# A change to a kernel

A Trainium2 kernel in Tile for eight cores. Each change is traced through the code before it is run; then its result is given, and at the end why.

## The inputs

From the reference program:

~~~python
D_MODEL = 1024
BATCH = 1
SEQ = 256
DEPTH = 2
N_MIXERS = 2
N_EVEN = (DEPTH + 1) // 2
N_ODD = DEPTH // 2
NORM_EPS = 1e-6
RWKV_HEAD_DIM = 64
RWKV_HEADS = D_MODEL // RWKV_HEAD_DIM
LORA_DECAY = 64
LORA_AAA = 64
LORA_MV = 32
LORA_GATE = 160
LNX_EPS = 64e-5
N_SHIFT_MIX = 6
S5_GROUP = 16
S5_GROUPS = D_MODEL // S5_GROUP
S5_STATE = 64
S5_DT_MIN = 1e-3
S5_DT_MAX = 1e-1
S5_EIG_MAX = -1e-4
D_FF = 2816
N_EXPERTS = 8
TOP_K = 2
D_EXPERT = 3584
MOE_BLOCK = 256
kernel_name = 'rwkv7_s5_moe_hybrid'
~~~

The reference program's inputs, by name, type and shape, before any split over the cores:

~~~text
x: bfloat16 [1, 256, 1024]
norm_mix: bfloat16 [2, 1024]
norm_ffn: bfloat16 [2, 1024]
final_norm: bfloat16 [1024]
rwkv_mu: bfloat16 [1, 6, 1024]
rwkv_w_rkv: bfloat16 [1, 3, 1024, 1024]
rwkv_w0: bfloat16 [1, 1024]
rwkv_w1: bfloat16 [1, 1024, 64]
rwkv_w2: bfloat16 [1, 64, 1024]
rwkv_a0: bfloat16 [1, 1024]
rwkv_a1: bfloat16 [1, 1024, 64]
rwkv_a2: bfloat16 [1, 64, 1024]
rwkv_g1: bfloat16 [1, 1024, 160]
rwkv_g2: bfloat16 [1, 160, 1024]
rwkv_k_k: bfloat16 [1, 1024]
rwkv_k_a: bfloat16 [1, 1024]
rwkv_r_k: bfloat16 [1, 16, 64]
rwkv_lnx_w: bfloat16 [1, 1024]
rwkv_lnx_b: bfloat16 [1, 1024]
rwkv_w_o: bfloat16 [1, 1024, 1024]
rwkv_v0: bfloat16 [0, 1024]
rwkv_v1: bfloat16 [0, 1024, 32]
rwkv_v2: bfloat16 [0, 32, 1024]
s5_lam_re: bfloat16 [1, 64, 64]
s5_lam_im: bfloat16 [1, 64, 64]
s5_log_step: bfloat16 [1, 64]
s5_b_re: bfloat16 [1, 64, 64, 16]
s5_b_im: bfloat16 [1, 64, 64, 16]
s5_c_re: bfloat16 [1, 64, 16, 64]
s5_c_im: bfloat16 [1, 64, 16, 64]
s5_d: bfloat16 [1, 1024]
s5_w_glu: bfloat16 [1, 1024, 2048]
s5_b_glu: bfloat16 [1, 2048]
ffn_gate: bfloat16 [1, 1024, 2816]
ffn_up: bfloat16 [1, 1024, 2816]
ffn_down: bfloat16 [1, 2816, 1024]
moe_router: bfloat16 [1, 1024, 8]
moe_gate: bfloat16 [1, 8, 1024, 3584]
moe_up: bfloat16 [1, 8, 1024, 3584]
moe_down: bfloat16 [1, 8, 3584, 1024]
~~~

## The kernel

This version passes the check below. Parts that the changes do not touch are left out, as marked.

~~~python
import math
from contextlib import ExitStack
import numpy as np
import ml_dtypes
import concourse.bass as bass
from concourse import mybir
A = mybir.ActivationFunctionType
O = mybir.AluOpType
X = mybir.AxisListType.X
BF = mybir.dt.bfloat16
F16 = mybir.dt.float16
F32 = mybir.dt.float32
CORES = ("core_a", "core_b", "hbm")
P, T, D, KD = 128, 256, 1024, 8
FS = 352
FE, NF = 3584, 28
L, NCH = 8, 32
SDEC = 0.5 * math.exp(-0.5)
GROUP = [list(range(8))]
def input_shard_spec():
    last = (None, None, CORES)
    mid = (None, CORES, None)
# ... lines 23 to 53 left out
def _const_f32():
    t = np.arange(T)
    m9 = np.repeat(np.arange(9), 4)
    c32 = np.tile(np.arange(NCH), 4)
    parts = {
        "rst": (t % 64 != 0).astype(np.float32),
        "m9": m9, "c8": L * c32,
        "cnz": np.tile(np.arange(NCH) != 0, 8),
# ... lines 62 to 69 left out
def kernel(tc, ins, outs):
    nc = tc.nc
    V, S, G, PE, SP = nc.vector, nc.scalar, nc.gpsimd, nc.tensor, nc.sync
    x, out = ins["x"], outs[0]
    st = ExitStack()
    with st:
        TOTAL = 206 * 1024
# ... lines 77 to 79 left out
        FIN = 12
        def ct(shape, dt=F32, name="t", to=None, fr=None, top=False):
            lo = ph[0] if fr is None else fr
            hi = max(lo, ph[0] if to is None else to)
            n = 2 if dt in (BF, F16) else 4
            for d_ in shape[1:]:
                n *= d_
            n = (n + 31) // 32 * 32
            busy = sorted((o, o + m) for o, m, a, b in live if a <= hi and lo <= b)
            cands = [0] + [e for _, e in busy] if not top else [TOTAL - n * (i_ + 1) for i_ in range(21)]
            for o in cands:
                if o >= 0 and o + n <= TOTAL and all(o + n <= a or b <= o for a, b in busy):
                    live.append((o, n, lo, hi))
                    return cp.tile(shape, dt, name=name, tag=f"{name}_{len(live)}", offset=o)
            raise ValueError(f"no room for {name} {n} in phases {lo}..{hi} {[(a_, b_-a_) for a_, b_ in busy]} {live}")
        ps = st.enter_context(tc.psum_pool(name="ps", bufs=8))
        def bank(dt=F32):
            return ps.tile([P, 512 if dt == F32 else 1024], dt, tag="b", name="b")
        def mm(o, l, r, start=True, stop=True):
            if l.dtype == F32:
                l = l.bitcast(mybir.dt.float32r)
            if r.dtype == F32:
                r = r.bitcast(mybir.dt.float32r)
            return PE.matmul(o, l, r, start=start, stop=stop, skip_group_check=True)
        def tr(o, i_, idn):
            if i_.dtype == F32:
                o, i_, idn = (a_.bitcast(mybir.dt.float32r) for a_ in (o, i_, idn))
            PE.transpose(o, i_, idn)
        pid = SP.partition_id()
        pid = SP.snap(pid)
# ... lines 110 to 112 left out
        cb = ct([P, cb_np.shape[1]], BF, "cb", to=FIN)
        id16 = ct([P, P], F16, "id16", to=FIN)
        epst = ct([P, 4], F32, "epst", to=FIN)
        pidf = ct([P, 1], F32, "pidf", to=FIN)
# ... lines 117 to 122 left out
        def C(k):
            o, n = cbo[k]
            return cb[:, o:o + n]
        def CF(k):
            o, n = cfo[k]
            return cf[:, o:o + n]
        def gate(dma, inst):
            tc.add_manual_dep(dma.ins, inst.ins.name, mybir.DependencyInfo(mybir.DependencyClass.Sync, mybir.DependencyReason.DATA), reason="keep the DMA queues free for an exchange")
        ident = C("ident")
        id32 = ct([P, P], F32, "id32", to=1)
        wz2 = ct([P, T], BF, "wz2", to=FIN)
        V.memset(wz2[:], 0.0)
        blk32, one128 = ct([P, P], F32, "blk32", to=1), ct([P, P], F32, "one128", to=4)
        for i, v_ in enumerate((1e-6, 64e-5, 8.5 * math.log(2.0), 1.0)):
            V.memset(epst[:, i:i + 1], v_)
        eps6, epsl, lnb, one1 = (epst[:, i:i + 1] for i in range(4))
        NCK = 7
        gch, uch, dch = [None] * NCK, [None] * NCK, [None] * NCK
        halves = [(c, u, h_) for c in range(NCK) for u in range(2) for h_ in range(2)]
        def load_next(n, after=None):
            while n > 0:
                c, u, h_ = halves.pop(0)
                lst, nm = (uch, "moe_up") if u else (gch, "moe_gate")
                w_ = 512
                if h_ == 0:
                    lst[c] = ct([P, KD, 512], BF, f"{'gu'[u]}{c}", 12, top=True)
                    if n >= 2:
                        halves.pop(0)
                    else:
                        w_ = 256
                else:
                    w_ = 256
                n -= w_ // 256
                o_ = 256 * h_
                d_ = SP.dma_start(out=lst[c][:, :, o_:o_ + w_], in_=ins[nm][0, 0].rearrange("(k p) f -> p k f", p=P)[:, :, 512 * c + o_:512 * c + o_ + w_])
                if after is not None:
                    gate(d_, after)
                    after = None
        def load_d(c):
            dch[c] = ct([P, 4, D], BF, f"d{c}", 12, fr=6, top=True)
            SP.dma_start(out=dch[c][:], in_=ins["moe_down"][0, 0].rearrange("(f p) d -> p f d", p=P)[:, 4 * c:4 * c + 4, :])
        pk = "(p k) n -> p k n"
        xt = ct([P, 2, D], BF, "xt")
        gb = ct([P, D], BF, "gb")
        vr, vr2 = ct([16, P], BF, "vr"), ct([25, P], BF, "vr2", to=1)
        muv = ct([P, 6, 8], BF, "muv")
        la = ct([P, KD, P], BF, "la")
        wr, wv = ct([P, 2, KD, P], BF, "wr", to=0.5), ct([P, KD, 160], BF, "wv", to=0.5)
        lg = ct([P, KD, P], BF, "lg", to=1)
        wa2 = ct([P, 2, P], BF, "wa2", to=0)
        ct5 = lambda shape, dt, name, to=3: ct(shape, dt, name, to, fr=0)
        WS = ct5([P, 4, 2, 8, P], F16, "WS", 4)
        V.memset(wa2[:], 0.0)
        nio = cbo["mm"][0]
        G.memset(one128[:], 1.0)
        S.preload_act_table_set("natural_log_exp_and_others")
        S.dma_start(out=gb[:], in_=ins["norm_mix"][0:1, :].broadcast_to([P, D]))
        G.dma_start(out=vr[4:8, :], in_=ins["s5_lam_re"][0].rearrange("(q a) p -> q (a p)", a=2))
        G.dma_start(out=vr[8:12, :], in_=ins["s5_lam_im"][0].rearrange("(q a) p -> q (a p)", a=2))
        G.dma_start(out=vr[0:1, :], in_=ins["rwkv_w0"][0:1, :])
        G.dma_start(out=vr[1:2, :], in_=ins["rwkv_a0"][0:1, :])
        bpb = ct5([P, 2, 4, 2, 16], F16, "bpb")
        CA = ct5([P, 2, 9, P], F16, "CA", 4)
        BA = ct5([P, 2, 8, P], F16, "BA")
        KT = ct5([P, 8, P], F16, "KT", 4)
        for t_ in (WS[:, 2:4], BA[:], bpb[:]):
            G.memset(t_.bitcast(F32), 0.0)
        SP.dma_start(out=xt[:, 0, :], in_=x[0, 0:P, :])
        SP.dma_start(out=xt[:, 1, :], in_=x[0, P:2 * P, :])
        SP.dma_start(out=cb[:, 0:nio], in_=cbd[:, 0:nio])
        with nc.allow_non_contiguous_dma(reason="small vectors"):
            SP.dma_start(out=vr[12:16, :].rearrange("q (a p) -> q a p", a=2), in_=ins["s5_log_step"][0].rearrange("(q a o) -> q a o", a=2, o=1).broadcast_to([4, 2, 64]))
            SP.dma_start(out=vr[2:3, :], in_=ins["rwkv_k_k"][0:1, :])
            SP.dma_start(out=vr[3:4, :], in_=ins["rwkv_k_a"][0:1, :])
            SP.dma_start(out=muv[:], in_=ins["rwkv_mu"][0].rearrange("m (p k) -> p m k", p=P))
        SP.dma_start(out=la[:, :, 0:64], in_=ins["rwkv_w1"][0].rearrange(pk, p=P))
        SP.dma_start(out=la[:, :, 64:128], in_=ins["rwkv_a1"][0].rearrange(pk, p=P))
# ... lines 200 to 209 left out
        fd = ct([P, 3, D], BF, "fd", to=3)
        load_next(2)
        SP.dma_start(out=vr2[0:16, :], in_=ins["norm_ffn"][:, :].rearrange("m (k p) -> (m k) p", p=P))
        for i, nm in enumerate(("rwkv_r_k", "rwkv_lnx_w", "rwkv_lnx_b", "s5_d")):
            src = ins[nm][0:1, :] if nm != "rwkv_r_k" else ins[nm][0].rearrange("h (o n) -> o (h n)", o=1)
            SP.dma_start(out=vr2[16 + i:17 + i, :], in_=src)
        SP.dma_start(out=vr2[22:23, :], in_=ins["norm_mix"][1:2, bass.ds(pid * P, P)])
        load_next(2)
        SP.dma_start(out=vr2[20:22, :], in_=ins["s5_b_glu"][0].rearrange("(h c) -> h c", h=2)[:, bass.ds(pid * P, P)])
        SP.dma_start(out=vr2[24:25, :], in_=ins["norm_ffn"][0:1, bass.ds(pid * P, P)])
# ... lines 220 to 232 left out
            SP.dma_start(out=cnat[:, i, :], in_=ins[nm][0].rearrange("g c p -> (g c) p"))
        wo = ct([P, KD, P], BF, "wo", to=2)
        SP.dma_start(out=wo[:], in_=ins["rwkv_w_o"][0].rearrange("(k p) n -> p k n", p=P))
        SP.dma_start(out=fu[:], in_=ins["ffn_up"][0].rearrange("(k p) f -> p k f", p=P))
        SP.dma_start(out=fd[:, 0:2, :], in_=ins["ffn_down"][0, 0:256, :].rearrange("(k p) d -> p k d", p=P))
        SP.dma_start(out=fd[0:96, 2, :], in_=ins["ffn_down"][0, 256:352, :])
        rt = ct([P, 8], BF, "rt", to=5)
        SP.dma_start(out=rt[:], in_=ins["moe_router"][0])
        SP.dma_start(out=pidf[:], in_=e8d[0:1, bass.ds(pid, 1)].broadcast_to([P, 1]))
        load_next(5)
        wz = ct([P, 512], BF, "wz")
        hnT = ct([P, KD, T + 2], F16, "hnT", to=1)
        bkt = ct([P, 2, 2, 2, P], F32, "bkt", to=1)
        V.memset(wz[:], 0.0)
        V.memset(hnT[:, :, 0:2], 0.0)
        V.memset(WS[:, 0:2], 0.0)
        mreg = ExitStack()
        mreg.enter_context(tc.manual_schedule(engines={mybir.EngineType.PE, mybir.EngineType.DVE}))
        bw = bank()
        for i in range(8):
# ... lines 253 to 259 left out
        xx = ct([P, KD, T], F16, "xx", to=1)
        tp = [bank(F16), bank(F16), bank(F16)]
        for h in range(2):
            S.activation((jun2 if h else junk)[:], xt[:, h, :], A.Square, accum_out=ssx[:, h:h + 1])
            S.activation(rsx[:, h:h + 1], ssx[:, h:h + 1], A.Ln, bias=eps6, scale=1.0 / D)
            S.activation(rsx[:, h:h + 1], rsx[:, h:h + 1], A.Exp, scale=-0.5)
        def norm_in(h):
            V.tensor_scalar(xn[:, h, :], xg_[:, h, :], rsx[:, h:h + 1], None, O.mult)
            xv_ = xn[:, h, :].rearrange("p (c k) -> p k c", k=KD)
            for k in range(KD):
                t_ = tp[0] if h == 0 else tp[1 + k // 4]
                PE.transpose(t_[:, P * k:P * k + P], xv_[:, k, :], id16[:])
        def shift_in(h):
            V.tensor_tensor(xx[:, :, P * h:P * h + P], hnT[:, :, 1 + P * h:1 + P * h + P], hnT[:, :, 2 + P * h:2 + P * h + P], O.subtract)
        V.tensor_tensor(xg_[:, 0, :], xt[:, 0, :], gb[:], O.mult)
        V.tensor_copy(id16[:], ident)
        norm_in(0)
        for i in range(4):
            mm(bw[:], wz[:, 0:P], xn[:, 0, 0:512])
        V.tensor_tensor(xg_[:, 1, :], xt[:, 1, :], gb[:], O.mult)
        V.tensor_copy(hnT[:, :, 2:2 + P], tp[0][:].rearrange("p (k t) -> p k t", k=KD))
        norm_in(1)
        vps = bank(BF)
        PE.transpose(vps[:, 0:16], vr[:], ident[0:16, 0:16])
        shift_in(0)
        for j in range(2):
            ks = slice(4 * j, 4 * j + 4)
            (V.tensor_copy if j else S.copy)(hnT[:, ks, 2 + P:2 + 2 * P], tp[1 + j][:, 512 * j:512 * j + 512].rearrange("p (k t) -> p k t", k=4))
        shift_in(1)
        V.tensor_copy(vec[:, 0:16], vps[:, 0:16])
        def vc(i, n=1):
            return vec[:, i:i + n]
        hb = ct([P, 6], F32, "hb", to=5)
        V.tensor_scalar(hb[:, 0:2], vec[:, 0:2], 0.5, None, O.mult)
        V.tensor_scalar(hb[:, 2:3], vc(3), 0.5, None, O.mult)
        V.tensor_scalar(hb[:, 3:4], vc(3), -0.5, 1.0, O.mult, O.add)
        def mub(m, n):
            return muv[:, m, :].unsqueeze(2).broadcast_to([P, KD, n])
        lam_, wrm, lgm = ct([P, KD, P], F16, "lam_"), ct([P, 2, KD, P], F16, "wrm", to=0.5), ct([P, KD, P], F16, "lgm", to=1)
        wvm = ct([P, KD, 160], F16, "wvm", to=0.5)
# ... lines 300 to 305 left out
        G.tensor_tensor(lgm[:], lg[:], mub(5, P), O.mult)
        G.memset(bkt[:], 0.0)
        w4 = lambda nm, n=4: ct5([P, n], F32, nm)
        lr, dt_, dr, di = w4("lr"), w4("dt_"), w4("dr"), w4("di")
# ... lines 310 to 318 left out
        NA = 36 + 128 + 4
# ... lines 320 to 336 left out
        def plain(o, w):
            for k in range(KD):
                mm(o, w(k), hnT[:, k, 2:2 + T], start=(k == 0), stop=False)
        def mixed(o, wm):
            for k in range(KD):
                mm(o, wm(k), xx[:, k, :], start=False, stop=(k == KD - 1))
# ... lines 343 to 357 left out
        kk, sq = wt0("kk"), wt0("sq")
        S.activation(sq[:], kps, A.Square, scale=vc(2))
        S.activation(th[:], b2[:, 0:T], A.Tanh, bias=hb[:, 0:1], scale=0.5)
        S.activation(ta[:], b1[:, T:2 * T], A.Tanh, bias=hb[:, 1:2], scale=0.5)
# ... lines 362 to 370 left out
        mixed(rps, lambda k: wrm[:, 0, k, :])
        V.tensor_scalar(kk[:], kps, vc(2), None, O.mult)
        ssk = wt("ssk")
        V.tensor_scalar(ssk[:], bs[:, 0:T], 1e-24, None, O.max)
# ... lines 375 to 378 left out
        S.activation(ssk[:], ssk[:], A.Exp, scale=-0.5, bias=lnb)
        an, kf, kp = wt("an"), wt("kf"), wt("kp")
        V.tensor_scalar(an[:], ta[:], -0.5, -0.5, O.mult, O.add)
        V.tensor_scalar(kf[:], ta[:], hb[:, 2:3], hb[:, 3:4], O.mult, O.add)
        V.tensor_tensor(kp[:], kps, kf[:], O.mult)
        ar = ct([P, 2, T], F32, "ar", to=1)
        bkT = ct([P, 2, T], F32, "bkT", to=1)
        c4 = lambda a: a.rearrange("p (c t) -> p c t", c=4)
        V.tensor_tensor(ar[:, 1, :], rps, ei[:], O.mult)
        V.tensor_tensor(an[:], an[:], ev[:], O.mult)
        V.tensor_tensor(bkT[:, 1, :], kp[:], ev[:], O.mult)
        V.tensor_tensor(kk[:], kk[:], ssk[:], O.mult)
        V.tensor_tensor(c4(ar[:, 0, :])[:, :, 1:64], c4(kk[:])[:, :, 1:64], c4(ei[:])[:, :, 0:63], O.mult)
        V.tensor_copy(c4(ar[:, 0, :])[:, :, 0:1], c4(kk[:])[:, :, 0:1])
        V.tensor_tensor(bkT[:, 0, :], an[:], kk[:], O.mult)
        rr = wt("rr")
        S.copy(rr[:], rps)
        def vproj(h):
            o = bv[:, 160 * h:160 * h + 160]
            for k in range(KD):
                mm(o, hnT[:, k, 2 + P * h:2 + P * h + P], wv[:, k, :], start=(h == 0 and k == 0), stop=False)
            for k in range(KD):
                mm(o, xx[:, k, P * h:P * h + P], wvm[:, k, :], start=False, stop=(k == KD - 1))
# ... lines 402 to 404 left out
        vproj(1)
        S.copy(vt16[:], bvv[:, :, 0:P])
        S.copy(vt[:], bvv)
        S.activation(er9[:], dr9[:], A.Exp)
        bg = bank()
        gops = []
        for k in range(KD):
            gops.append(lambda k=k: mm(bg[:, 0:T], lg[:, k, :], hnT[:, k, 2:2 + T], start=(k == 0), stop=False))
        for k in range(KD):
            gops.append(lambda k=k: mm(bg[:, 0:T], lgm[:, k, :], xx[:, k, :], start=False, stop=(k == KD - 1)))
        ph[0] = 1
        def gpop(n):
            for _ in range(n):
                gops.pop(0)()
        gpop(2)
        units = [(hd, h) for hd in range(2) for h in range(2)]
        hs = lambda hd: slice(64 * hd, 64 * hd + 64)
        tsl = lambda h: slice(P * h, P * h + P)
        bB, bC = [bank(), bank()], [bank(), bank()]
        M = ct([P, 4, P], F16, "M0")
        MN = ct([P, 2, 4, P], F16, "MN")
        DE = ct([P, 2, 4, P], F16, "DE")
        pr = lambda b, a=0: b[:].rearrange("p (u a t) -> p u a t", u=2, a=2)[:, :, a, :]
        msk2 = lambda k: C(k).unsqueeze(1).broadcast_to([P, 2, P])
        for hd in range(2):
            u2 = slice(2 * hd, 2 * hd + 2)
            for h in range(2):
                mm(bB[hd][:, T * h:T * h + T].rearrange("p (a t) -> p a t", a=2), bkT[hs(hd), 0, tsl(h)], ar[hs(hd), :, tsl(h)])
            V.tensor_tensor(MN[:, 0, u2], pr(bB[hd]), msk2("mu_s"), O.mult)
            for h in range(2):
                mm(bC[hd][:, T * h:T * h + T].rearrange("p (a t) -> p a t", a=2), bkT[hs(hd), 1, tsl(h)], ar[hs(hd), :, tsl(h)])
        S.copy(DE[:, 0, 0:2], pr(bB[0], 1))
        for hd in range(2):
            u2 = slice(2 * hd, 2 * hd + 2)
            tM = bank(F16)
            for i in range(2):
                PE.transpose(tM[:, P * i:P * i + P], MN[:, 0, 2 * hd + i, :], id16[:])
            S.copy(M[:, u2], tM[:, 0:T].rearrange("p (u t) -> p u t", u=2))
            V.tensor_tensor(MN[:, 1, u2], pr(bC[hd]), msk2("mu_s"), O.mult)
        S.copy(DE[:, 0, 2:4], pr(bB[1], 1))
        V.tensor_tensor(DE[:, 1, 0:2], pr(bC[0], 1), msk2("mu_i"), O.mult)
        for u in range(2):
            G.tensor_tensor(DE[:, 0, 2 * u:2 * u + 2], DE[:, 0, 2 * u:2 * u + 2], msk2("mu_i"), O.mult)
        gpop(2)
        bX = [bank(), bank()]
        def xin():
            for i, (hd, h) in enumerate(units):
                mm(bX[hd][:, P * h:P * h + 64], ar[:, 0, tsl(h)], id32[:, hs(hd)], start=(h == 0))
                mm(bX[hd][:, P * h + 64:P * h + P], MN[:, 1, i, :], vt16[:, h, hs(hd)], start=False)
        v2_ = lambda t_, j: t_[:, T * j:T * j + T].rearrange("p (u t) -> p u t", u=2)
        mats, mts = [M], [MN[:, 0]]
        def square(lev):
            a_, at = mats[lev], mts[lev]
            n1, n2 = ct([P, 4, P], F16, f"Ma{lev % 2}"), ct([P, 4, P], F16, f"Mb{lev % 3}")
            for j in range(2):
# ... lines 460 to 462 left out
                for i in range(2):
                    mm(b2_[:, P * i:P * i + P], a_[:, 2 * j + i, :], at[:, 2 * j + i, :])
                S.copy(n1[:, 2 * j:2 * j + 2], v2_(b1_, 0))
                V.tensor_copy(n2[:, 2 * j:2 * j + 2], v2_(b2_, 0))
            mats.append(n1)
            mts.append(n2)
        Xbs = []
        def xcopy(lev):
            Xb = ct([P, 4, P], F16, f"Xb{lev % 2}")
            S.copy(Xb[:, 0:2], v2_(bX[0], 0))
            V.tensor_copy(Xb[:, 2:4], v2_(bX[1], 0))
            Xbs.append(Xb)
        def xmul(lev):
            for i in range(4):
                mm(bX[i // 2][:, P * (i % 2):P * (i % 2) + P], mts[lev][:, i, :], Xbs[lev][:, i, :], start=False)
        ct5 = lambda shape, dt, name, to=3: ct(shape, dt, name, to, fr=1)
        G.tensor_tensor(rr[:], rr[:], kp[:], O.mult)
        G.memset(CA[:].bitcast(F32), 0.0)
        G.memset(KT[:].bitcast(F32), 0.0)
        wt = lambda nm, dt=F32, to=None: ct([P, T], dt, nm, 1 if to is None else to)
        def fill(b_, n):
            for _ in range(n):
                mm(b_[:, T:2 * T], wz2[:, 0:P], wz2[:], start=False)
        for lev in range(5):
            square(lev)
            if lev:
                xmul(lev - 1)
            else:
                xin()
            if lev < 4:
                gpop(3)
            xcopy(lev)
            if lev == 0:
                V.tensor_tensor(DE[:, 1, 2:4], pr(bC[1], 1), msk2("mu_i"), O.mult)
            if lev == 2:
                V.reciprocal(den[:], den[:])
            if lev == 1:
                vp2 = bank(BF)
                PE.transpose(vp2[:, 0:25], vr2[:], ident[0:25, 0:25])
                V.tensor_copy(vec[:, 16:41], vp2[:, 0:25])
                V.tensor_scalar(hb[:, 4:5], vc(37), 0.5, None, O.mult)
            if lev in (2, 3):
                if lev == 2:
                    tb = bank()
                i = lev - 2
                for h in range(2):
                    tr(tb[:, (2 * i + h) * P:(2 * i + h) * P + P], bkT[:, i, P * h:P * h + P], id32[:])
            if lev >= 3:
                cc_ = 4 - lev
                r_ = slice(64 * cc_, 64 * cc_ + 64)
                S.copy(bkt[r_, cc_, 0], tb[r_, 0:T].rearrange("p (h c) -> p h c", h=2))
        S.copy(bkt[64:128, 1, 1], tb[64:128, T:2 * T].rearrange("p (h c) -> p h c", h=2))
        V.tensor_copy(bkt[0:64, 0, 1], tb[0:64, T:2 * T].rearrange("p (h c) -> p h c", h=2))
        fill(bg, 2)
        xmul(4)
        fill(bg, 3)
        gt = ct([P, 2, T], F32, "gt")
        gh = ct([P, 2, T], F16, "gh")
        tv = bank()
        for h in range(2):
            tr(tv[:, P * h:P * h + P], vt[:, h, 0:P], id32[:])
        for h in range(2):
            tr(tv[0:32, T + P * h:T + P * h + P], vt[:, h, P:160], id32[:])
        xcopy(5)
        xmul(5)
        fill(bg, 3)
        PQ = ct([P, 2, 2, 2, 64], F32, "PQ")
        xv = [b_[:, 0:T].rearrange("p (h a c) -> p a h c", h=2, a=2) for b_ in bX]
        PQ16 = ct([P, 2, 2, 2, 64], F16, "PQ16")
        for t_ in (PQ, PQ16):
            S.copy(t_[:, :, :, 0], xv[0])
            V.tensor_copy(t_[:, :, :, 1], xv[1])
        rk = ct([P, T], F16, "rk", 1)
        V.tensor_scalar(rk[:], rr[:], vc(32), None, O.mult)
        bvs = ct([P, T], F32, "bvs", 1)
        S.copy(bvs[:], tv[:, 0:T])
        S.preload_act_table_set("silu_and_others")
        S.activation(gt[:, 0, :], bg[:, 0:T], A.Tanh, scale=0.5)
        S.activation(gt[0:32, 1, :], tv[0:32, T:2 * T], A.Tanh, scale=0.5)
        S.activation(sn[:], ang[:], A.Sin)
        S.activation(em1[:], dr[:], A.Tanh, scale=0.5)
        S.preload_act_table_set("natural_log_exp_and_others")
        both = lambda a, h: PQ[:, a, h].rearrange("p d c -> p (d c)")
        bF, bH, bR = bank(), [bank(), bank()], bank()
        bY = [bank(), bank()]
        FT, RT = ct([P, 2, P], F32, "FT"), ct([P, T], F32, "RT")
        Sc = [None] + [ct([P, P], F32, f"S{c}") for c in range(3)]
        def state_in(c):
            h, cc = c // 2, c % 2
            o = bH[c > 0][:, P * c:P * c + P]
            mm(o, bkt[:, cc, 0, h, :], both(1, h), start=(c < 2), stop=False)
            mm(o, bkt[:, cc, 1, h, :], vt[:, h, 0:P], start=False, stop=(c == 0))
        def trans(c):
            h, cc = c // 2, c % 2
            o = bF[:, P * (c - 1):P * c]
            mm(o, both(0, h), bkt[:, cc, 0, h, :], start=(c == 1), stop=False)
            mm(o, ident, ident, start=False)
        def reads(h):
            for hd in range(2):
                mm(bR[hs(hd), tsl(h)], PQ16[:, 0, h, hd, :], DE[:, 0, 2 * hd + h, :])
        def state(c):
            V.scalar_tensor_tensor(Sc[c + 1][:], bH[c > 0][:, P * c:P * c + P], ei[:, 64 * c + 63:64 * c + 64], C("blk"), O.mult, O.mult)
        def intra(h):
            for hd in range(2):
                o, i = bY[h][:, 64 * hd:64 * hd + 64], 2 * hd + h
                mm(o, DE[:, 0, i, :], PQ16[:, 1, h, hd, :], start=(hd == 0), stop=False)
                mm(o, DE[:, 1, i, :], vt16[:, h, hs(hd)], start=False, stop=True)
        def inter(c):
            h, cc = c // 2, c % 2
            mm(bY[h][hs(cc), 0:P], RT[:, 64 * c:64 * c + 64], Sc[c][:], start=False)
        st6, mv = ct([P, 4, 6], F32, "st6"), ct([P, 4, 2], F32, "mv")
        def stats(h):
            for i in (2 * h, 2 * h + 1):
                V.bn_stats(st6[:, i, :], bY[h][:, 64 * (i % 2):64 * (i % 2) + 64])
            for i in (2 * h, 2 * h + 1):
                V.bn_aggr(mv[:, i, :], st6[:, i, :])
        def carry(c):
            mm(bH[1][:, P * c:P * c + P], FT[:, c - 1, :], Sc[c][:], start=False)
# ... lines 581 to 583 left out
        trans(2)
        V.tensor_tensor(FT[:], bF[:, 0:T].rearrange("p (c t) -> p c t", c=2), msk2("blk"), O.mult)
        state_in(1)
        state_in(2)
        reads(0)
        reads(1)
        carry(1)
        V.tensor_tensor(RT[:], bR[:, 0:T], ar[:, 1, :], O.add)
        state(1)
        intra(0)
        V.tensor_scalar(gh[:, 0, :], gt[:, 0, :], 0.5, 0.5, O.mult, O.add)
        V.tensor_scalar(gh[0:32, 1, :], gt[0:32, 1, :], 0.5, 0.5, O.mult, O.add)
        carry(2)
        state(2)
        bG2 = bank()
        mm(bG2[:, T:2 * T], C("blk"), rk[:])
        mm(bG2[:, 0:T], g2a[:], gh[:, 0, :], start=False, stop=False)
        mm(bG2[:, 0:T], g2b[:], gh[0:32, 1, :], start=False)
        inter(1)
        intra(1)
        inter(2)
        inter(3)
        stats(0)
        stats(1)
        rs4 = ct([P, 4, 1], F32, "rs4")
        yn = ct([P, 2, P], F16, "yn")
        yg, yw = wt("yg", F16, to=2), wt("yw")
        nmr = ct([P, 4, 1], F32, "nmr")
        nmr = ct([P, 4, 1], F32, "nmr")
        def affine(h):
            ty = bank(F16)
            PE.transpose(ty[:, 0:P], yn[:, h, :], id16[:])
            V.tensor_tensor(yw[:, tsl(h)], ty[:, 0:P], wg_[:, tsl(h)], O.mult)
            V.tensor_tensor(yg[:, tsl(h)], yw[:, tsl(h)], bg_[:, tsl(h)], O.add)
        wg_, bg_ = wt("wg_"), wt("bg_")
        S.activation(wg_[:], bG2[:, 0:T], A.Copy, scale=vc(33))
        S.activation(rs4[:], mv[:, :, 1:2], A.Ln, bias=epsl)
        S.activation(rs4[:], rs4[:], A.Exp, scale=-0.5)
        V.tensor_tensor(bvs[:], bG2[:, T:2 * T], bvs[:], O.mult)
        V.scalar_tensor_tensor(bg_[:], bvs[:], vc(34), bG2[:, 0:T], O.add, O.mult)
        V.scalar_tensor_tensor(nmr[:, 2:4], mv[:, 2:4, 0:1], -1.0, rs4[:, 2:4], O.mult, O.mult)
        for hd in range(2):
            V.tensor_scalar(yn[:, 0, hs(hd)], bY[0][:, hs(hd)], mv[:, hd, 0:1], rs4[:, hd, :], O.subtract, O.mult)
            S.activation(yn[:, 1, hs(hd)], bY[1][:, hs(hd)], A.Identity, bias=nmr[:, 2 + hd, :], scale=rs4[:, 2 + hd, :])
        fill(bR, 4)
        affine(0)
        affine(1)
        xtp = bank(BF)
        for h in range(2):
            PE.transpose(xtp[:, P * h:P * h + P], xs[:, h, :], ident)
        xT = ct([P, T], F32, "xT", to=2)
        S.copy(xT[:], xtp[:, 0:T])
        mkt = ct([P, 1], F32, "mkt", to=FIN)
        def exchange(dst, src, pat, key):
            with tc.collective(replica_groups=GROUP, shared_outs=[dst], sems=1) as cc:
                (recv,) = cc.sems
                cc.remote_dma_broadcast_einops(dst, src, remote_sem=recv, **{key: pat})
                cc.wait_inc(recv, 16, acquire=[dst])
            return G.memset(mkt[:], 0.0)
        def warm(n, dep):
            bw_ = bank()
            for _ in range(n):
                mm(bw_[:, 0:T], ident, dep)
# ... lines 647 to 666 left out
        G.tensor_tensor(cim[:], cim[:], den[:], O.mult)
        bq = ct5([P, 2, 4, 16], F32, "bq")
        tq = ct5([P, 4, 16], F32, "tq")
        cb4 = lambda a: a[:].unsqueeze(2).broadcast_to([P, 4, 16])
        def bbar():
            G.tensor_tensor(bq[:, 0], bb[:, 0], cb4(cre), O.mult)
            G.tensor_tensor(tq[:], bb[:, 1], cb4(cim), O.mult)
            G.tensor_tensor(bq[:, 0], bq[:, 0], tq[:], O.subtract)
            G.tensor_tensor(bq[:, 1], bb[:, 1], cb4(cre), O.mult)
            G.tensor_tensor(tq[:], bb[:, 0], cb4(cim), O.mult)
            G.tensor_tensor(bq[:, 1], bq[:, 1], tq[:], O.add)
        cq = ct5([P, 2, 4, 16], F32, "cq")
        tcp = bank(BF)
        for i in range(2):
            for par in range(2):
                PE.transpose(tcp[64 * par:64 * par + 64, P * i:P * i + P], cnat[:, i, :], ident)
        for par in range(2):
            r = slice(64 * par, 64 * par + 64)
            V.tensor_copy(cq[r], tcp[r, 0:256].rearrange("p (i q a c) -> p i q a c", i=2, q=4, a=2)[:, :, :, par, :])
        t1, t2, t1p, t2p = (ct([P, 9, 64], F32, f"t{i}", 3, fr=1 if i < 3 else 2) for i in range(1, 5))
        def powmul(dst, src, n, i, eng, t1, t2, what="ps"):
            v4 = lambda t: t.rearrange("p m (q f) -> p m q f", q=4)
            a = lambda i: am[:, i, 0:4 * n].rearrange("p (m q) -> p m q", q=4).unsqueeze(3).broadcast_to([P, n, 4, 16])
            s_ = lambda i: src[:, i].unsqueeze(1).broadcast_to([P, n, 4, 16])
            if "p" in what:
                eng.tensor_tensor(v4(t1[:, 0:n]), s_(0), a(i), O.mult)
                eng.tensor_tensor(v4(t2[:, 0:n]), s_(1), a(1 - i), O.mult)
            if "s" in what:
                for par in range(2):
                    r = slice(64 * par, 64 * par + 64)
                    d_ = dst[r, i].rearrange("p m (q a c) -> p m q a c", q=4, a=2)[:, :, :, par, :]
                    eng.tensor_tensor(d_, v4(t1[r, 0:n]), v4(t2[r, 0:n]), O.add if i else O.subtract)
        bw8 = wz2
        ph[0] = 2
        AG, A2A = "R p f -> S p R f", "R p S f -> S p R f"
        yall = ct([P, 8, T], F16, "yall")
        mk = exchange(yall[:], yg[:], AG, "repeat")
        load_next(2, mk)
        bbar()
        powmul(BA, bq, 8, 0, V, t1, t2)
        powmul(CA, cq, 9, 0, G, t1p, t2p, "p")
        warm(13, yg[:])
        bo = bank()
        for k in range(KD):
            mm(bo[:, 0:T], wo[:, k, :], yall[:, k, :], start=(k == 0), stop=(k == KD - 1))
        h1 = ct([P, T], F32, "h1", to=3)
        V.tensor_tensor(h1[:], bo[:, 0:T], xT[:], O.add)
        h1b = wt("h1b", F16)
        V.tensor_scalar(h1b[:], h1[:], vc(40), None, O.mult)
        wg5 = ct([P, KD, 2, P], BF, "wg5", to=5)
        ph[0] = 3
        hall = ct([P, 8, T], F16, "hall")
        exchange(hall[:], h1b[:], AG, "repeat")
        sq1, row1, rows1 = ct([P, T], BF, "sq1", 3, fr=2), ct([P, 2], F32, "row1", 3, fr=2), ct([P, 8, 2], F32, "rows1", 3, fr=2)
        V.tensor_tensor(sq1[:], h1[:], h1[:], O.mult)
        br1 = bank()
        for h in range(2):
            mm(br1[:, h:h + 1], sq1[:, P * h:P * h + P], C("ones")[:, 0:1], start=(h == 0))
        V.tensor_copy(row1[:], br1[:, 0:2])
        mk = exchange(rows1[:], row1[:], AG, "repeat")
        for i in range(2):
            d_ = SP.dma_start(out=wg5[:, :, i, :], in_=ins["s5_w_glu"][0].rearrange("(k p) c -> p k c", p=P)[:, :, bass.ds(pid * P + D * i, P)])
            if i == 0:
                gate(d_, mk)
        SP.dma_start(out=fns[:], in_=ins["final_norm"][:].rearrange("(o d) -> o d", o=1)[:, bass.ds(pid * P, P)].broadcast_to([P, P]))
        load_next(3)
        def ws_tr(i):
            tw = bank(F16)
            for m in range(8):
                PE.transpose(tw[:, P * m:P * m + P], BA[:, i, m, :], id16[:])
            return tw
        def ws_ev(i, tw, qs, eng):
            for q in qs:
                r = slice(32 * q, 32 * q + 32)
                eng(WS[r, q, i], tw[r].rearrange("p (m s) -> p m s", m=8))
        powmul(BA, bq, 8, 1, V, t1, t2)
        dgd = ct([P, P], F32, "dgd", 4, fr=3)
        V.tensor_scalar(dgd[:], ident, vc(35), None, O.mult)
        warm(2, wz2[:])
        tw0 = ws_tr(0)
        warm(16, wz2[:])
        def bcast_rms(rows_, nm, table, filler=None):
            rs_, dg = ct([P, 2], F32, nm), ct([P, 2, P], F32, nm + "d")
            V.tensor_reduce(rs_[:], rows_[:].rearrange("p r h -> p h r"), op=O.add, axis=X)
            if filler is not None:
                filler()
            S.activation(rs_[:], rs_[:], A.Ln, bias=eps6, scale=1.0 / D)
            S.activation(rs_[:], rs_[:], A.Exp, scale=-0.5)
            S.preload_act_table_set(table)
            o_ = bank()
            for h in range(2):
                V.tensor_scalar(dg[:, h, :], ident, rs_[:, h:h + 1], None, O.mult)
            return o_, lambda: [mm(o_[:, P * h:P * h + P], one128[:], dg[:, h, :], start=(h == 0)) for h in range(2)]
        bgu = [bank() for _ in range(3)]
        rb, act = wt("rb"), ct([P, 3, T], F16, "act")
        powmul(CA, cq, 9, 0, G, t1p, t2p, "s")
        brb, bmm = bcast_rms(rows1, "rs1", "silu_and_others", lambda: ws_ev(0, tw0, (0,), V.tensor_copy))
        ws_ev(0, tw0, (1,), S.copy)
        for par in range(2):
            r = slice(64 * par, 64 * par + 64)
            G.tensor_copy(bpb[r, 0, :, par, :], bq[r, 0])
            G.tensor_scalar(bpb[r, 1, :, par, :], bq[r, 1], -1.0, None, O.mult)
        for m in range(3):
            n = 128 if m < 2 else 96
# ... lines 771 to 776 left out
        for m in range(3):
# ... lines 778 to 782 left out
            if m == 0:
                powmul(CA, cq, 9, 1, V, t1, t2, "p")
                powmul(CA, cq, 9, 1, G, t1, t2, "s")
            V.tensor_tensor(act[0:n, m, :], gs[0:n], us[0:n], O.mult)
            if m == 0:
                ws_ev(0, tw0, (3,), S.copy)
        part = ct([P, 8, T], F16, "part")
        bd = [bank() for _ in range(4)]
        for ms in ((0, 1), (2,)):
            for s2 in range(4):
# ... lines 793 to 797 left out
                if ms[0]:
                    (V.tensor_copy if s2 % 2 else S.copy)(part[:, 2 * s2:2 * s2 + 2, :], bd[s2][:].rearrange("p (s t) -> p s t", s=2))
        prc = ct([P, 8, T], F16, "prc")
        S.preload_act_table_set("natural_log_exp_and_others")
        mk = exchange(prc[:], part[:], A2A, "rearrange")
        load_next(1, mk)
        cosT, sinT = ct([P, 2, 128], F32, "cosT", 4), ct([P, 2, 128], F32, "sinT", 4)
        for i in range(2):
# ... lines 806 to 814 left out
        ws_ev(1, tw1, (0, 2), V.tensor_copy)
        ws_ev(1, tw1, (1, 3), S.copy)
        bK = bank()
        for q in range(4):
            o = bK[32 * q:32 * q + 32, 0:256].rearrange("p (m c) -> p m c", m=8)
            bl2 = bpb[:].rearrange("p i q a c -> p i (q a c)")
            mm(o, bl2[:, 0, 32 * q:32 * q + 32], CA[:, 0, 0:8, 32 * q:32 * q + 32], start=True, stop=False)
            mm(o, bl2[:, 1, 32 * q:32 * q + 32], CA[:, 1, 0:8, 32 * q:32 * q + 32], start=False)
        warm(16, wz2[:])
        for q in range(4):
            r = slice(32 * q, 32 * q + 32)
            V.tensor_copy(KT[r, :, r], bK[r, 0:256].rearrange("p (m c) -> p m c", m=8))
        b5 = bank()
        for k in range(8):
# ... lines 829 to 832 left out
        V.tensor_tensor(sq2[:], h2[:], h2[:], O.mult)
        V.tensor_tensor(KT[:, 0, :], KT[:, 0, :], dgd[:], O.add)
        ph[0] = 4
        wt5 = lambda nm, dt=F32, to=None: ct([P, T], dt, nm, to)
        br2 = bank()
        for h in range(2):
            mm(br2[:, h:h + 1], sq2[:, P * h:P * h + P], C("ones")[:, 0:1], start=(h == 0))
        row, rows = ct([P, 2], F32, "row"), ct([P, 8, 2], F32, "rows")
        V.tensor_copy(row[:], br2[:, 0:2])
        hw = wt5("hw")
        V.tensor_scalar(hw[:], h2[:], vc(38), None, O.mult)
        mk = exchange(rows[:], row[:], AG, "repeat")
        load_next(4, mk)
        warm(8, wz2[:])
        br3, bmm = bcast_rms(rows, "rs2", "gelu_apprx_tanh_and_others")
        bmm()
        u5 = wt5("u5", F16)
        V.tensor_tensor(u5[:], hw[:], br3[:, 0:T], O.mult)
        u8 = u5[:].rearrange("p (c j) -> p c j", j=L)
        bSt = bank()
        for i in range(2):
            for q in range(4):
# ... lines 855 to 860 left out
        for tau in range(L):
            mm(y8[:, :, tau:L], KT[:, tau, :], u8[:, :, 0:L - tau], start=(tau == 0), stop=False)
        warm(11, wz2[:])
        sv = bSt[:, 0:256].rearrange("p (i f) -> p i f", i=2)
        p1, p2, gg = ct([P, 2, 128], F32, "p1"), ct([P, 2, 128], F32, "p2"), ct([P, 2, 128], F32, "gg")
# ... lines 866 to 877 left out
        for j in range(L):
            for q in range(4):
                r = slice(32 * q, 32 * q + 32)
                for i in range(2):
                    PE.matmul(y8[r, 1:NCH, j], CA[:, i, 1 + j, r], H5[:, i, q, 0:NCH - 1], start=False, stop=(i == 1), skip_group_check=True)
        yg5 = wt5("yg5", F16)
        S.activation(yg5[:], byy[:, 0:T], A.Gelu_apprx_tanh)
        ph[0] = 5
        y5 = ct([P, 8, T], F16, "y5")
        mk = exchange(y5[:], yg5[:], AG, "repeat")
        load_next(2, mk)
        bz = [bank(), bank()]
        Rg = ct([P, 8], F32, "Rg", to=5)
        V.tensor_scalar(Rg[:], rt[:], vc(39), None, O.mult)
        S.preload_act_table_set("silu_and_others")
        bl = bank()
        warm(11, wz2[:])
        for h in range(2):
            PE.matmul(bl[:, 16 * h:16 * h + 8], h2[:, P * h:P * h + P], Rg[:], start=(h == 0), stop=False, skip_group_check=True)
        for i in (1, 0):
            for k in range(KD):
# ... lines 899 to 901 left out
        V.tensor_scalar(t2z[:], t2z[:], 0.5, 0.5, O.mult, O.add)
        V.scalar_tensor_tensor(zz[:], bz[0][:, 0:T], vc(36), t2z[:], O.add, O.mult)
        h3b, sq3 = wt5("h3b", F16), wt5("sq3", BF)
        V.tensor_tensor(h3b[:], zz[:], h2[:], O.add)
        S.activation(sq3[:], h3b[:], A.Square)
        for h in range(2):
            PE.matmul(bl[:, 16 * h:16 * h + 8], zz[:, P * h:P * h + P], Rg[:], start=False, stop=True, skip_group_check=True)
        t3 = bank(F16)
        for h in range(2):
# ... lines 911 to 913 left out
        PW = P + 2 * 9
# ... lines 915 to 920 left out
        mk = exchange(hxf[:], minef[:], AG, "repeat")
# ... lines 922 to 995 left out
        def slots_all():
            b_ = bank()
            mm(b_[:, 0:8], C("triu"), m8b[:, 0, :])
            mm(b_[:, 8:16], C("triu"), m8b[:, 1, :], start=True, stop=False)
            mm(b_[:, 8:16], C("ones"), m8b[:, 0, :], start=False)
            for h in range(2):
                mm(b_[:, 16:24], C("ones"), m8b[:, h, :], start=(h == 0), stop=(h == 1))
            V.tensor_copy(pa[:].rearrange("p h e -> p (h e)"), b_[:, 0:16])
            V.tensor_reduce(gcf[:], b_[:, 16:24], op=O.max, axis=X)
            V.tensor_copy(gcnt[:], gcf[:])
        gcf = ct([P, 1], F32, "gcf", to=7)
        gcnt = ct([P, 1], mybir.dt.int32, "gcnt", to=12)
        def onehot(Pg, lo, n):
            return [lambda h=h, e=e: V.tensor_scalar(Pg[:, h, e, :], C("iota")[:, lo:lo + n], pa[:, h, e:e + 1], g8[:, h, e:e + 1], O.is_equal, O.mult)
                    for e in range(8) for h in range(2)]
# ... lines 1011 to 1046 left out
        CW = 96
        RW = T - CW
        def expert(lo, n, blks, to, ts):
# ... lines 1050 to 1060 left out
            YT = ct([P, KD, P], F16, "YT", to=to)
            down(lo, blks, hT, YT, Ye)
            return Ye, Pg
        def combine(Ye, Pg, lo, blks, base, dst):
# ... lines 1065 to 1067 left out
            PT = ct([P, nb, 8, T], F16, "PT")
# ... lines 1069 to 1125 left out
~~~

## The check

Each version is built for the chip and then run in the instruction-level simulator with its race detector on. The run must end, and the outputs must be finite and agree with the reference within bounds. A version can fail by a data race, a semaphore race, a deadlock, NaN or inf, wrong values, a read of memory that it has not written, or a refusal by the build. The simulator fills memory that was never written with NaN and refuses most reads of bytes that still belong to an earlier tile. Tile gives a tile its slot at its first write; tiles of one tag take their slots in the order in which the code first writes them, while other ready work may be reordered; a deadlock over slots is found when the kernel is built.

## Change 1, to the kernel above

~~~diff
--- before.py
+++ after.py
@@ -165,7 +165,7 @@
         xt = ct([P, 2, D], BF, "xt")
         gb = ct([P, D], BF, "gb")
         vr, vr2 = ct([16, P], BF, "vr"), ct([25, P], BF, "vr2", to=1)
-        muv = ct([P, 6, 8], BF, "muv")
+        muv = ct([P, 6, 8], BF, "muv", to=1)
         la = ct([P, KD, P], BF, "la")
         wr, wv = ct([P, 2, KD, P], BF, "wr", to=0.5), ct([P, KD, 160], BF, "wv", to=0.5)
         lg = ct([P, KD, P], BF, "lg", to=1)
@@ -239,7 +239,7 @@
         rt = ct([P, 8], BF, "rt", to=5)
         SP.dma_start(out=rt[:], in_=ins["moe_router"][0])
         SP.dma_start(out=pidf[:], in_=e8d[0:1, bass.ds(pid, 1)].broadcast_to([P, 1]))
-        load_next(5)
+        load_next(3)
         wz = ct([P, 512], BF, "wz")
         hnT = ct([P, KD, T + 2], F16, "hnT", to=1)
         bkt = ct([P, 2, 2, 2, P], F32, "bkt", to=1)
@@ -277,14 +277,14 @@
         for i in range(4):
             mm(bw[:], wz[:, 0:P], xn[:, 0, 0:512])
         V.tensor_tensor(xg_[:, 1, :], xt[:, 1, :], gb[:], O.mult)
-        V.tensor_copy(hnT[:, :, 2:2 + P], tp[0][:].rearrange("p (k t) -> p k t", k=KD))
+        S.copy(hnT[:, :, 2:2 + P], tp[0][:].rearrange("p (k t) -> p k t", k=KD))
         norm_in(1)
         vps = bank(BF)
         PE.transpose(vps[:, 0:16], vr[:], ident[0:16, 0:16])
-        shift_in(0)
         for j in range(2):
             ks = slice(4 * j, 4 * j + 4)
             (V.tensor_copy if j else S.copy)(hnT[:, ks, 2 + P:2 + 2 * P], tp[1 + j][:, 512 * j:512 * j + 512].rearrange("p (k t) -> p k t", k=4))
+        shift_in(0)
         shift_in(1)
         V.tensor_copy(vec[:, 0:16], vps[:, 0:16])
         def vc(i, n=1):
@@ -416,7 +416,6 @@
         def gpop(n):
             for _ in range(n):
                 gops.pop(0)()
-        gpop(2)
         units = [(hd, h) for hd in range(2) for h in range(2)]
         hs = lambda hd: slice(64 * hd, 64 * hd + 64)
         tsl = lambda h: slice(P * h, P * h + P)
@@ -424,6 +423,7 @@
         M = ct([P, 4, P], F16, "M0")
         MN = ct([P, 2, 4, P], F16, "MN")
         DE = ct([P, 2, 4, P], F16, "DE")
+        raw = ct([P, 3, 2, P], F32, "raw")
         pr = lambda b, a=0: b[:].rearrange("p (u a t) -> p u a t", u=2, a=2)[:, :, a, :]
         msk2 = lambda k: C(k).unsqueeze(1).broadcast_to([P, 2, P])
         for hd in range(2):
@@ -433,18 +433,21 @@
             V.tensor_tensor(MN[:, 0, u2], pr(bB[hd]), msk2("mu_s"), O.mult)
             for h in range(2):
                 mm(bC[hd][:, T * h:T * h + T].rearrange("p (a t) -> p a t", a=2), bkT[hs(hd), 1, tsl(h)], ar[hs(hd), :, tsl(h)])
-        S.copy(DE[:, 0, 0:2], pr(bB[0], 1))
+        S.copy(raw[:, 0], pr(bB[0], 1))
+        gpop(3)
         for hd in range(2):
             u2 = slice(2 * hd, 2 * hd + 2)
             tM = bank(F16)
             for i in range(2):
                 PE.transpose(tM[:, P * i:P * i + P], MN[:, 0, 2 * hd + i, :], id16[:])
+            if hd == 0:
+                gpop(1)
             S.copy(M[:, u2], tM[:, 0:T].rearrange("p (u t) -> p u t", u=2))
             V.tensor_tensor(MN[:, 1, u2], pr(bC[hd]), msk2("mu_s"), O.mult)
-        S.copy(DE[:, 0, 2:4], pr(bB[1], 1))
+        S.copy(raw[:, 1], pr(bB[1], 1))
         V.tensor_tensor(DE[:, 1, 0:2], pr(bC[0], 1), msk2("mu_i"), O.mult)
         for u in range(2):
-            G.tensor_tensor(DE[:, 0, 2 * u:2 * u + 2], DE[:, 0, 2 * u:2 * u + 2], msk2("mu_i"), O.mult)
+            G.tensor_tensor(DE[:, 0, 2 * u:2 * u + 2], raw[:, u], msk2("mu_i"), O.mult)
         gpop(2)
         bX = [bank(), bank()]
         def xin():
@@ -476,9 +479,6 @@
             for i in range(4):
                 mm(bX[i // 2][:, P * (i % 2):P * (i % 2) + P], mts[lev][:, i, :], Xbs[lev][:, i, :], start=False)
         ct5 = lambda shape, dt, name, to=3: ct(shape, dt, name, to, fr=1)
-        G.tensor_tensor(rr[:], rr[:], kp[:], O.mult)
-        G.memset(CA[:].bitcast(F32), 0.0)
-        G.memset(KT[:].bitcast(F32), 0.0)
         wt = lambda nm, dt=F32, to=None: ct([P, T], dt, nm, 1 if to is None else to)
         def fill(b_, n):
             for _ in range(n):
@@ -490,10 +490,11 @@
             else:
                 xin()
             if lev < 4:
-                gpop(3)
+                gpop(1)
             xcopy(lev)
             if lev == 0:
-                V.tensor_tensor(DE[:, 1, 2:4], pr(bC[1], 1), msk2("mu_i"), O.mult)
+                S.copy(raw[:, 2], pr(bC[1], 1))
+                G.tensor_tensor(DE[:, 1, 2:4], raw[:, 2], msk2("mu_i"), O.mult)
             if lev == 2:
                 V.reciprocal(den[:], den[:])
             if lev == 1:
@@ -512,10 +513,9 @@
                 r_ = slice(64 * cc_, 64 * cc_ + 64)
                 S.copy(bkt[r_, cc_, 0], tb[r_, 0:T].rearrange("p (h c) -> p h c", h=2))
         S.copy(bkt[64:128, 1, 1], tb[64:128, T:2 * T].rearrange("p (h c) -> p h c", h=2))
-        V.tensor_copy(bkt[0:64, 0, 1], tb[0:64, T:2 * T].rearrange("p (h c) -> p h c", h=2))
-        fill(bg, 2)
+        G.tensor_tensor(rr[:], rr[:], kp[:], O.mult)
         xmul(4)
-        fill(bg, 3)
+        gpop(3)
         gt = ct([P, 2, T], F32, "gt")
         gh = ct([P, 2, T], F16, "gh")
         tv = bank()
@@ -524,8 +524,9 @@
         for h in range(2):
             tr(tv[0:32, T + P * h:T + P * h + P], vt[:, h, P:160], id32[:])
         xcopy(5)
+        V.tensor_copy(bkt[0:64, 0, 1], tb[0:64, T:2 * T].rearrange("p (h c) -> p h c", h=2))
         xmul(5)
-        fill(bg, 3)
+        gpop(3)
         PQ = ct([P, 2, 2, 2, 64], F32, "PQ")
         xv = [b_[:, 0:T].rearrange("p (h a c) -> p a h c", h=2, a=2) for b_ in bX]
         PQ16 = ct([P, 2, 2, 2, 64], F16, "PQ16")
@@ -533,7 +534,6 @@
             S.copy(t_[:, :, :, 0], xv[0])
             V.tensor_copy(t_[:, :, :, 1], xv[1])
         rk = ct([P, T], F16, "rk", 1)
-        V.tensor_scalar(rk[:], rr[:], vc(32), None, O.mult)
         bvs = ct([P, T], F32, "bvs", 1)
         S.copy(bvs[:], tv[:, 0:T])
         S.preload_act_table_set("silu_and_others")
@@ -595,14 +595,15 @@
         V.tensor_scalar(gh[0:32, 1, :], gt[0:32, 1, :], 0.5, 0.5, O.mult, O.add)
         carry(2)
         state(2)
+        V.tensor_scalar(rk[:], rr[:], vc(32), None, O.mult)
+        inter(1)
+        intra(1)
+        inter(2)
+        inter(3)
         bG2 = bank()
         mm(bG2[:, T:2 * T], C("blk"), rk[:])
         mm(bG2[:, 0:T], g2a[:], gh[:, 0, :], start=False, stop=False)
         mm(bG2[:, 0:T], g2b[:], gh[0:32, 1, :], start=False)
-        inter(1)
-        intra(1)
-        inter(2)
-        inter(3)
         stats(0)
         stats(1)
         rs4 = ct([P, 4, 1], F32, "rs4")
@@ -610,24 +611,24 @@
         yg, yw = wt("yg", F16, to=2), wt("yw")
         nmr = ct([P, 4, 1], F32, "nmr")
         nmr = ct([P, 4, 1], F32, "nmr")
-        def affine(h):
-            ty = bank(F16)
-            PE.transpose(ty[:, 0:P], yn[:, h, :], id16[:])
-            V.tensor_tensor(yw[:, tsl(h)], ty[:, 0:P], wg_[:, tsl(h)], O.mult)
-            V.tensor_tensor(yg[:, tsl(h)], yw[:, tsl(h)], bg_[:, tsl(h)], O.add)
         wg_, bg_ = wt("wg_"), wt("bg_")
         S.activation(wg_[:], bG2[:, 0:T], A.Copy, scale=vc(33))
         S.activation(rs4[:], mv[:, :, 1:2], A.Ln, bias=epsl)
         S.activation(rs4[:], rs4[:], A.Exp, scale=-0.5)
         V.tensor_tensor(bvs[:], bG2[:, T:2 * T], bvs[:], O.mult)
-        V.scalar_tensor_tensor(bg_[:], bvs[:], vc(34), bG2[:, 0:T], O.add, O.mult)
         V.scalar_tensor_tensor(nmr[:, 2:4], mv[:, 2:4, 0:1], -1.0, rs4[:, 2:4], O.mult, O.mult)
         for hd in range(2):
             V.tensor_scalar(yn[:, 0, hs(hd)], bY[0][:, hs(hd)], mv[:, hd, 0:1], rs4[:, hd, :], O.subtract, O.mult)
             S.activation(yn[:, 1, hs(hd)], bY[1][:, hs(hd)], A.Identity, bias=nmr[:, 2 + hd, :], scale=rs4[:, 2 + hd, :])
-        fill(bR, 4)
-        affine(0)
-        affine(1)
+        V.scalar_tensor_tensor(bg_[:], bvs[:], vc(34), bG2[:, 0:T], O.add, O.mult)
+        fill(bR, 9)
+        ty = [bank(F16), bank(F16)]
+        for h in range(2):
+            PE.transpose(ty[h][:, 0:P], yn[:, h, :], id16[:])
+        for h in range(2):
+            V.tensor_tensor(yw[:, tsl(h)], ty[h][:, 0:P], wg_[:, tsl(h)], O.mult)
+        for h in range(2):
+            V.tensor_tensor(yg[:, tsl(h)], yw[:, tsl(h)], bg_[:, tsl(h)], O.add)
         xtp = bank(BF)
         for h in range(2):
             PE.transpose(xtp[:, P * h:P * h + P], xs[:, h, :], ident)
@@ -703,12 +704,14 @@
         mk = exchange(yall[:], yg[:], AG, "repeat")
         load_next(2, mk)
         bbar()
-        powmul(BA, bq, 8, 0, V, t1, t2)
-        powmul(CA, cq, 9, 0, G, t1p, t2p, "p")
-        warm(13, yg[:])
+        G.memset(CA[:].bitcast(F32), 0.0)
+        G.memset(KT[:].bitcast(F32), 0.0)
+        powmul(BA, bq, 8, 0, V, t1, t2, "p")
+        warm(18, yg[:])
         bo = bank()
         for k in range(KD):
             mm(bo[:, 0:T], wo[:, k, :], yall[:, k, :], start=(k == 0), stop=(k == KD - 1))
+        warm(8, wz2[:])
         h1 = ct([P, T], F32, "h1", to=3)
         V.tensor_tensor(h1[:], bo[:, 0:T], xT[:], O.add)
         h1b = wt("h1b", F16)
@@ -719,10 +722,12 @@
         exchange(hall[:], h1b[:], AG, "repeat")
         sq1, row1, rows1 = ct([P, T], BF, "sq1", 3, fr=2), ct([P, 2], F32, "row1", 3, fr=2), ct([P, 8, 2], F32, "rows1", 3, fr=2)
         V.tensor_tensor(sq1[:], h1[:], h1[:], O.mult)
+        powmul(CA, cq, 9, 0, G, t1p, t2p, "p")
         br1 = bank()
         for h in range(2):
             mm(br1[:, h:h + 1], sq1[:, P * h:P * h + P], C("ones")[:, 0:1], start=(h == 0))
         V.tensor_copy(row1[:], br1[:, 0:2])
+        powmul(BA, bq, 8, 0, V, t1, t2, "s")
         mk = exchange(rows1[:], row1[:], AG, "repeat")
         for i in range(2):
             d_ = SP.dma_start(out=wg5[:, :, i, :], in_=ins["s5_w_glu"][0].rearrange("(k p) c -> p k c", p=P)[:, :, bass.ds(pid * P + D * i, P)])
@@ -742,9 +747,9 @@
         powmul(BA, bq, 8, 1, V, t1, t2)
         dgd = ct([P, P], F32, "dgd", 4, fr=3)
         V.tensor_scalar(dgd[:], ident, vc(35), None, O.mult)
-        warm(2, wz2[:])
+        warm(9, wz2[:])
         tw0 = ws_tr(0)
-        warm(16, wz2[:])
+        warm(5, wz2[:])
         def bcast_rms(rows_, nm, table, filler=None):
             rs_, dg = ct([P, 2], F32, nm), ct([P, 2, P], F32, nm + "d")
             V.tensor_reduce(rs_[:], rows_[:].rearrange("p r h -> p h r"), op=O.add, axis=X)
@@ -842,7 +847,7 @@
         hw = wt5("hw")
         V.tensor_scalar(hw[:], h2[:], vc(38), None, O.mult)
         mk = exchange(rows[:], row[:], AG, "repeat")
-        load_next(4, mk)
+        load_next(5, mk)
         warm(8, wz2[:])
         br3, bmm = bcast_rms(rows, "rs2", "gelu_apprx_tanh_and_others")
         bmm()
~~~

### Trace

1. The hunks, in diff order.
- `muv` gets `to=1` (96 bytes per partition kept one phase longer).
- `load_next(5)` becomes `load_next(3)`, and later `load_next(4, mk)` becomes `load_next(5, mk)`.
- The first half of `hnT` is copied by S. `shift_in(0)` follows the second-half copies.
- The first `gpop(2)` goes, and a new `raw` [P,3,2,P] F32 appears. S copies bB[0], bB[1] and bC[1] into it, and G masks into DE.
- The gpop counts and places change, and the `fill(bg, ..)` calls go.
- The `rr` product, the CA/KT memsets, the `bkt[0:64,0,1]` copy, `rk`, the bG2 matmuls and `bg_` move.
- `affine` becomes loops over two `ty` banks, and `fill(bR, 9)` replaces 4.
- `powmul(BA,..,0)` splits into "p" and "s", `powmul(CA,..,0,"p")` moves to phase 3, and the warm counts change.

2. `muv` is read by `mub`, for example in `G.tensor_tensor(lgm[:], lg[:], mub(5, P), O.mult)`. A longer lifetime only stops phase-1 tiles from taking its bytes.

3. Weight loads. `halves` holds 7*2*2 = 28 entries. The printed calls summed to 2+2+5+2+3+1+4+2 = 21; now they give 2+2+3+2+3+1+5+2 = 20. By hand: 2 loads g0; 2 loads u0; 3 loads g1 whole and the first half of u1. Then 2 loads u1's second half and g2's first; 3 loads g2's second and u2 whole; 1 loads g3's first. Then 5 loads g3's second, u3 and g4 whole; 2 loads u4 whole. Every `h_ == 1` entry finds its tile already in `lst[c]`, because the entry before it created it. Eight entries remain, all of chunks 5 and 6, where seven remained before. Would the last entry be left unloaded? A later call with a literal count would leave half of u6 unwritten; a call with `len(halves)` would not. The calls for those entries lie in left-out lines, so this stays a risk and not a finding.

4. `hnT`. `tp[0]` is a [P,1024] F16 bank, and ScalarE may read PSUM. The destination [P,8,128] matches the rearranged view. `shift_in(0)` reads columns 1..128 and 2..129: columns 0:2 come from the memset, 2:130 from the S copy. Does the DVE order block itself? DVE does norm_in(1), then copies tp[2], then subtracts. The S copies need only PE transposes, which need `xn`, written earlier on DVE. No instruction in the chain needs the subtraction, so there is no cycle.

5. gops. The list has 8 + 8 = 16 entries. New pops: 3 + 1 + 2, then one for each of lev 0..3 (4), then 3 + 3, giving 16. The first popped has `start=True`; the rest accumulate on bg[:,0:T]. `S.activation(gt[:, 0, :], bg[:, 0:T], ...)` is written after the last pop. PE keeps program order, since matmuls start and complete in order. `lg`, `lgm`, `xx` and `hnT` live to phase 1, where all pops lie. The removed fills wrote bg[:,T:2T] only, which no printed line reads.

6. `raw`. `pr(bB[0], 1)` is [P,2,P] F32, and `raw[:, 0]` has the same shape. Slots 0, 1 and 2 are each written by S before G reads `raw[:, u]` for u=0,1 and `raw[:, 2]`. GpSimd cannot touch PSUM, as the Trainium skill's PSUM page states; here G sees only `raw`, `cb` and `DE`, all SBUF. DE[:,0,0:2], DE[:,0,2:4] and DE[:,1,2:4] are each still written once, DE[:,1,0:2] by V, all before `reads` and `intra`. The names match.

7. PSUM slots, 8 of tag "b". bg is now first written after bB0, bC0, bB1 and bC1: five banks, then two tM make seven. bB0 is freed by the MN product and the first raw copy, bB1 likewise. At lev 0, bg, bC1 and up to four square banks make six, and bX makes eight. bC1's last reader is now an S copy instead of a V product; it depends only on old matmuls. At lev 1, vp2 and square need banks freed by copies that wait on earlier PE work only. So does a later `tb` hold things up? Its last reader, `V.tensor_copy(bkt[0:64, 0, 1], ...)`, now comes after `xcopy(5)`. Before it PE needs bg, bX (2), tb and tv, five, with square(4)'s banks drained by copies already issued. `xcopy(5)` needs xmul(4), which precedes the tv transposes. The count closes without a wait on a later instruction.

8. `bkt[0:64,0,1]` is written before the printed `state_in` definition and its calls, so its reader still follows. The zeroed parts are untouched.

9. `rr`, `rk`, bG2. G forms rr*kp after lev 4; V forms rk after state(2); PE multiplies `C("blk")` by rk after inter(3). V's rk waits on G, which needs nothing after carry(2). PE's inter(3) needs state(2), earlier on V; stats need inter, later on V. In bG2 the first matmul has start, then columns 0:T are written with `start=False`: cleared bits overwrite, then accumulate. Could phase-1 tiles such as FT or RT take rr's bytes before rk reads them? That would need rr to end before phase 1; rr's `wt` definition is left out. The old code also read rr in phase 1, after PQ and PQ16 were allocated, which suggests it lives to 1 without proving it.

10. Tail. V orders bvs, nmr, both halves of `yn[:, 0]`, then bg_; bg_ reads updated bvs and bG2. yg reads bg_ later. `ty` takes two banks beside bY (2), bG2, bR and xtp: at most seven. `fill(bR, 9)` writes columns T:2T with zeros from wz2, while RT and `bR[:, 0:T]` were read earlier; the same bank is serialized by Tile.

11. powmul. "p" writes t1 and t2 for BA part 0; the next V writer of t1 and t2 is `powmul(BA, bq, 8, 1, ...)`, after "s". Between them stand only h1, h1b, sq1 and row1. BA part 0's "s" precedes `ws_tr(0)`, which reads BA[:,0]. CA "p" uses t1p and t2p, alive in phases 2..3, and its "s" comes later on G. The memset of CA precedes every write of CA, and KT's precedes `V.tensor_copy(KT[r, :, r], ...)`; both tiles live 0..4. bq and cq live to 3.

12. warm. Each call takes one bank, writes it with start and is never read; `warm(8, wz2[:])` beside bo adds one. Nothing numeric changes.

13. Space. `raw` adds 3072 bytes in phase 1, but g2 (8192 bytes) now starts in phase 2 instead of phase 0. The total cannot be formed from the printed lines.

14. Weighing. Every printed path closes. The riskiest new access is G reading `raw`, closed by the three S copies that fill all three slots. What remains open is the extra weight half left to unseen calls, then rr's lifetime. The forecast is a pass.

Verdict before the run: it passes the check (chance of passing: 75 in 100).

### Result

The version passed the check.

## Why change 1 passed

A near version produced NaN or inf:

~~~text
concourse.bass_interp.WorkerFailure: Worker process crashed during simulation: 2 (exit code 1), 3 (exit code 1), 4 (exit code 1), 5 (exit code 1), 8 (exit code 1)
Worker 2 raised bass_rust.NonfiniteError: DE_466 has 6 nonfinite elements, 0.018310546875%
(The other workers' errors are in this exception's `raised`, and on stderr.)
~~~

From that version to this one (the hunks that bear on the fault; 8 others are left out):

~~~diff
--- before.py
+++ after.py
@@ -424,4 +424,5 @@
         MN = ct([P, 2, 4, P], F16, "MN")
         DE = ct([P, 2, 4, P], F16, "DE")
+        raw = ct([P, 3, 2, P], F32, "raw")
         pr = lambda b, a=0: b[:].rearrange("p (u a t) -> p u a t", u=2, a=2)[:, :, a, :]
         msk2 = lambda k: C(k).unsqueeze(1).broadcast_to([P, 2, P])
@@ -433,5 +434,5 @@
             for h in range(2):
                 mm(bC[hd][:, T * h:T * h + T].rearrange("p (a t) -> p a t", a=2), bkT[hs(hd), 1, tsl(h)], ar[hs(hd), :, tsl(h)])
-        S.copy(DE[:, 0, 0:2], pr(bB[0], 1))
+        S.copy(raw[:, 0], pr(bB[0], 1))
         gpop(3)
         for hd in range(2):
@@ -444,8 +445,8 @@
             S.copy(M[:, u2], tM[:, 0:T].rearrange("p (u t) -> p u t", u=2))
             V.tensor_tensor(MN[:, 1, u2], pr(bC[hd]), msk2("mu_s"), O.mult)
-        S.copy(DE[:, 0, 2:4], pr(bB[1], 1))
+        S.copy(raw[:, 1], pr(bB[1], 1))
         V.tensor_tensor(DE[:, 1, 0:2], pr(bC[0], 1), msk2("mu_i"), O.mult)
         for u in range(2):
-            G.tensor_tensor(DE[:, 0, 2 * u:2 * u + 2], DE[:, 0, 2 * u:2 * u + 2], msk2("mu_i"), O.mult)
+            G.tensor_tensor(DE[:, 0, 2 * u:2 * u + 2], raw[:, u], msk2("mu_i"), O.mult)
         gpop(2)
         bX = [bank(), bank()]
@@ -496,6 +494,6 @@
             xcopy(lev)
             if lev == 0:
-                S.copy(DE[:, 1, 2:4], pr(bC[1], 1))
-                G.tensor_tensor(DE[:, 1, 2:4], DE[:, 1, 2:4], msk2("mu_i"), O.mult)
+                S.copy(raw[:, 2], pr(bC[1], 1))
+                G.tensor_tensor(DE[:, 1, 2:4], raw[:, 2], msk2("mu_i"), O.mult)
             if lev == 2:
                 V.reciprocal(den[:], den[:])
~~~

The delicate place is the causal mask. `pr(bB[0], 1)`, `pr(bB[1], 1)` and `pr(bC[1], 1)` are unmasked products of `ar` with `bkT`; `ar[:, 1, :]` carries `ei` and `bkT` carries `ev`. The lines that form `ei` and `ev` are left out, and nothing printed bounds the entries that the mask will discard. `DE` is F16, whose largest finite value is 65504. An unmasked value that rounds above that becomes inf when stored, and inf times a mask zero is NaN.

This version stores into `raw = ct([P, 3, 2, P], F32, "raw")`, and G multiplies by `msk2("mu_i")` before anything reaches F16 `DE`. Discarded entries become exact zeros. That is the rule, from the code's dtypes and number-format arithmetic.

The near version wrote `S.copy(DE[:, 1, 2:4], pr(bC[1], 1))` and masked in place. Its message reports 6 nonfinite elements of `DE_466` as 0.018310546875%, so 32768 elements, exactly one [P, 2, P] slice. The message does not name the instruction. The `bC[1]` copy is the likely one: the earlier passing kernel also copied both `bB` slices unmasked into F16 and passed, but masked `bC[1]` directly out of PSUM with `V.tensor_tensor(DE[:, 1, 2:4], ...)`. Its `bB` copies survived only because those values fitted F16 on this input.

On a chip. No chip run of this version is shown, and a pass in the simulator leaves that open.

The trace in hindsight. The forecast was right, but the trace never weighed the range of F16. Step 1 noted that `raw` is F32, but step 6 closed the access only by shape, memory and who writes first. Step 14 picked the right access and gave that incomplete reason.

Step 6 is false where it says `DE[:,0,0:2]` and `DE[:,0,2:4]` are "still written once": before the change each was written twice, by `S.copy` and then by G in place. Overlooking that dropped intermediate hid the point of `raw`.

The counts hold: 16 pops, 20 loaded halves with 8 left, 3072 bytes for `raw`. The pass settles for the simulator the doubts over the last weight half and the life of `rr`, which rested on left-out lines, and the space that step 13 could not total.

To carry over. When a masked product is split into a copy and a later multiply, check that the intermediate's dtype can hold the unmasked values, because a zero mask cannot remove an inf.
